# A change to a kernel

A Trainium2 kernel in raw Bass. Each change is traced through the code before it is run; then its result is given, and at the end why.

## The inputs

From the reference program:

~~~python
D_MODEL = 1024
BATCH = 1
SEQ = 1024
DEPTH = 1
CHUNK = 64
HEAD_DIM = 64
SB_HEADS = D_MODEL // 4 // HEAD_DIM
SB_WIDTH = SB_HEADS * HEAD_DIM
SB_BLOCK = 128
LRU_WIDTH = D_MODEL // 2
LRU_BLOCKS = 8
LRU_BLOCK_DIM = LRU_WIDTH // LRU_BLOCKS
LRU_C = 8.0
CONV_WIDTH = 4
SWA_HEADS = D_MODEL // 4 // HEAD_DIM
SWA_KV_HEADS = 2
SWA_GROUP = SWA_HEADS // SWA_KV_HEADS
SWA_WIDTH = SWA_HEADS * HEAD_DIM
SWA_KV_WIDTH = SWA_KV_HEADS * HEAD_DIM
WINDOW = 128
WINDOW_CHUNKS = WINDOW // CHUNK
REL_BUCKETS = 32
REL_MAX_DIST = 128
D_MIX = SB_WIDTH + LRU_WIDTH + SWA_WIDTH
D_IN = 3 * SB_WIDTH + 2 * LRU_WIDTH + SWA_WIDTH + 2 * SWA_KV_WIDTH
D_FF = 4 * D_MODEL
EPS = 1e-6
NEG_INF = -1e30
kernel_name = "hymba_style_sb_rglru_swa_encoder"
_drawn_inputs = setup_inputs
def setup_inputs(seed: int = 0) -> dict:
    key = jax.random.key(seed)
    ks = jax.random.split(key, 20)
    f32 = jnp.float32
    L = DEPTH
    def nrm(k, shape, scale):
        return jax.random.normal(k, shape, f32) * scale
    def gain(k, shape):
        return 1.0 + 0.05 * jax.random.normal(k, shape, f32)
    a0 = jax.random.uniform(ks[10], (L, LRU_WIDTH), f32, 0.9, 0.999)
    return {
        "x": jax.random.normal(ks[0], (BATCH, SEQ, D_MODEL), f32),
        "g_pre_mix": gain(ks[1], (L, D_MODEL)),
        "w_in": nrm(ks[2], (L, D_MODEL, D_IN), D_MODEL ** -0.5),
        "conv_w": nrm(ks[3], (L, CONV_WIDTH, LRU_WIDTH), CONV_WIDTH ** -0.5),
        "conv_b": nrm(ks[4], (L, LRU_WIDTH), 0.01),
        "lru_wa": nrm(ks[5], (L, LRU_BLOCKS, LRU_BLOCK_DIM, LRU_BLOCK_DIM), LRU_BLOCK_DIM ** -0.5),
        "lru_ba": nrm(ks[6], (L, LRU_WIDTH), 0.01),
        "lru_wx": nrm(ks[7], (L, LRU_BLOCKS, LRU_BLOCK_DIM, LRU_BLOCK_DIM), LRU_BLOCK_DIM ** -0.5),
        "lru_bx": nrm(ks[8], (L, LRU_WIDTH), 0.01),
        "lru_lambda": jnp.log(a0) - jnp.log1p(-a0),
        "swa_sinks": nrm(ks[9], (L, SWA_HEADS), 0.5),
        "rel_bias": nrm(ks[11], (REL_BUCKETS, SWA_HEADS), 0.5),
        "g_group": gain(ks[12], (L, D_MIX)),
        "w_out": nrm(ks[13], (L, D_MIX, D_MODEL), D_MIX ** -0.5),
        "g_post_mix": gain(ks[14], (L, D_MODEL)),
        "g_pre_mlp": gain(ks[15], (L, D_MODEL)),
        "w_ff_in": nrm(ks[16], (L, D_MODEL, D_FF), D_MODEL ** -0.5),
        "w_ff_out": nrm(ks[17], (L, D_FF, D_MODEL), D_FF ** -0.5),
        "g_post_mlp": gain(ks[18], (L, D_MODEL)),
    }
def setup_inputs(seed=0):
    import zlib
    import numpy as np
    out = dict(_drawn_inputs(seed))
    spreads = {}
    factors = {'lru_ba': 41.591, 'lru_bx': 29.392, 'swa_sinks': 200.0}
    for name, (base, spread) in spreads.items():
        noise = np.random.default_rng([zlib.crc32(name.encode()), seed]).standard_normal(out[name].shape)
        drawn = base * np.exp(spread * noise) if base else spread * noise
        out[name] = __import__('jax').numpy.asarray(drawn.astype(out[name].dtype))
    for name, factor in factors.items():
        out[name] = (out[name] * factor).astype(out[name].dtype)
    return out
~~~

## The kernel

This version passes the check below. Parts that the changes do not touch are left out, as marked.

~~~python
import math
from contextlib import ExitStack
import numpy as np
import concourse.bass as bass
from concourse import mybir
F32 = mybir.dt.float32
F32R = mybir.dt.float32r
U32 = mybir.dt.uint32
ALU = mybir.AluOpType
ACT = mybir.ActivationFunctionType
AX_X = mybir.AxisListType.X
P = 128
BANK = 512
S = 1024
D = 1024
HEAD = 64
CHUNK = 64
DFF = 4 * D
LRU_TILES = 4
EPS = 1e-6
NEG_INF = -1e30
SIGN = 0x80000000
LRU_C = 8.0
CONV_WIDTH = 4
SCALE = 1.0 / math.sqrt(HEAD)
GELU_C = 2.0 * math.sqrt(2.0 / math.pi)
TOK = S // P
KD = D // P
HALVES = S // BANK
GRANULE = 256
IN_COLS = [768, 1024, 1280, 1536, 0, 256, 512, 1792, 2048]
N_IN = len(IN_COLS)
OUT_K = 4
N_OUT = 4
FF_STEP = 512
N_STEPS = DFF // FF_STEP
G0 = N_IN + N_OUT
REL_BUCKETS = 32
REL_SPAN = 3 * CHUNK - 1
def bucket_onehot():
    starts = [0, 1, 2, 3, 4, 5, 6, 7, 8, 12, 16, 23, 32, 46, 64, 91]
    table = np.zeros((REL_BUCKETS, REL_SPAN + 1), np.float32)
    for m in range(REL_SPAN):
        rel = m - (2 * CHUNK - 1)
        bucket = sum(abs(rel) >= s for s in starts) - 1
        table[bucket + (REL_BUCKETS // 2 if rel > 0 else 0), m] = 1.0
    return table
def encoder_layer(nc, x, g_pre_mix, w_in, conv_w, conv_b, lru_wa, lru_ba, lru_wx, lru_bx,
                  lru_lambda, swa_sinks, rel_bias, g_group, w_out, g_post_mix, g_pre_mlp,
                  w_ff_in, w_ff_out, g_post_mlp, onehot, out):
    h_dram = nc.dram_tensor("h_spill", [S, D], F32, kind="Internal").ap()
    rel_dram = nc.dram_tensor("rel_row", [4, REL_SPAN + 1], F32, kind="Internal").ap()
    with ExitStack() as ctx:
        K = 1024
        base = (nc.sbuf_base + 31) // 32 * 32
        ACT_AT, W_AT, STAGE_AT, Y_AT, X_AT, WORK_AT, CONST_AT = (
            base, base + 64 * K, base + 96 * K, base + 104 * K, base + 136 * K,
            base + 176 * K, base + 200 * K)
        cursor = [CONST_AT]
        def at(name, shape, offset, dt=F32):
            return nc.alloc_sbuf_tensor_at(name, shape, dt, offset=offset)
        def const(name, width):
            t = at(name, [P, width], cursor[0])
            cursor[0] += (4 * width + 31) // 32 * 32
            return t
        def sem(name):
            return ctx.enter_context(nc.semaphore(name))
        act_hi = at("act_hi", [P, KD, S], ACT_AT, F32R)
        act_lo = at("act_lo", [P, KD, S], ACT_AT + 32 * K, F32R)
        vtok = at("vtok", [P, TOK, 256], ACT_AT)
        cvtok = at("cvtok", [P, TOK, P], ACT_AT + 8 * K)
# ... lines 72 to 91 left out
        xr = at("xr", [P, 10, S], X_AT)
        f_hi = at("f_hi", [P, OUT_K, S], X_AT, F32R)
        f_lo = at("f_lo", [P, OUT_K, S], X_AT + 16 * K, F32R)
        relu = at("relu", [P, 2, S], X_AT + 32 * K)
        work = at("work", [P, 6, S], WORK_AT)
# ... lines 97 to 130 left out
        ps = ctx.enter_context(nc.psum_tensor("ps", [P, 8, BANK], F32))
# ... lines 132 to 167 left out
        grp_sq, grp_sum, grp_var, grp_rs0, mix_hi, mix_lo = (
            sem("grp_sq"), sem("grp_sum"), sem("grp_var"), sem("grp_rs0"),
            sem("mix_hi"), sem("mix_lo"))
        y_ready, y_added = sem("y_ready"), sem("y_added")
        xb_loaded = [sem(f"xb_loaded{i}") for i in range(2)]
        rows_loaded, y_scaled, h_ready, h_stored = (
# ... lines 174 to 176 left out
        h_loaded, out_scaled, out_ready, out_stored = (
            sem("h_loaded"), sem("out_scaled"), sem("out_ready"), sem("out_stored"))
        act_step, dve_step, pool_step = sem("act_step"), sem("dve_step"), sem("pool_step")
        f_squared = sem("f_squared")
        block = ctx.enter_context(nc.Block())
        def proj_tile(g, n):
            if g < 4:
                return xr[:, 2 * g + n, :]
            if g < 8:
                return y[:, 2 * (g - 4) + n, :]
            return xr[:, 8 + n, :]
        sq_t = [y[:, 0, :], y[:, 1, :]]
        sk_t = [y[:, 2, :], y[:, 3, :]]
        sv_t = [y[:, 4, :], y[:, 5, :]]
        cq_t = [y[:, 6, :], y[:, 7, :]]
        ck_t, cv_t = xr[:, 8, :], xr[:, 9, :]
        o_t = [work[:, 0, :], work[:, 1, :], *[xr[:, 4 + c, :] for c in range(LRU_TILES)],
               work[:, 2, :], work[:, 3, :]]
        def w_slot(t, slot, kind):
            v = t[:, slot, :]
            return (v.rearrange("p (k n) -> p k n", k=KD) if kind == "in"
                    else v.rearrange("p (k n) -> p k n", k=OUT_K))
        GROUPS = ((2, 3, 4, 5), (6, 7), (0, 1))
        Y0 = 6 * TOK
        N_EARLY = 9
        def bank_out(n):
            return 5 if n < N_EARLY else 4 + n % 4
        def early(s):
            return max(0, N_EARLY * (s - 2) // (len(SB) - 2))
        def banks_out(n):
            return TOK * (n if n <= 2 else 2 * n - 2)
        def tile_copied(g, n):
            return 4 * g + 3 + n
        def slot_free(eng, g, q=None, m=None):
            if q is None:
                if 2 <= g < N_IN + 2:
                    eng.wait_ge(proj_ready, 4 * (g - 1))
                elif g >= N_IN + 2:
                    eng.wait_ge(y_ready, banks_out(g - 1 - N_IN))
            elif m == 1:
                eng.wait_ge(y_ready, Y0 + 16 * q)
            elif m < 4:
                eng.wait_ge(hid_ready, 8 * q + 4 * (m - 1))
            else:
                eng.wait_ge(y_ready, Y0 + 16 * q + 8)
        SB = [(p, half, j, max(0, P * j - BANK * half))
              for p in range(2) for half in range(HALVES)
              for j in reversed(range(4 * (half + 1)))]
        def first_of_chain(s):
            return s == 0 or SB[s][:2] != SB[s - 1][:2]
        def last_of_chain(s):
            return s == len(SB) - 1 or SB[s][:2] != SB[s + 1][:2]
        def chain_of(s):
            return 2 * SB[s][0] + SB[s][1]
        def diagonal(s):
            return SB[s][2] * P >= SB[s][1] * BANK
        def masked(eng, s, raw, on_diagonal):
            if diagonal(s):
                eng.wait_ge(on_diagonal, sum(diagonal(r) for r in range(s + 1)))
            else:
                eng.wait_ge(raw, s + 1)
        def carries(s):
            return sum(not last_of_chain(r) for r in range(s + 1))
        def adds(s):
            return sum(not first_of_chain(r) for r in range(s + 1))
        SPLIT_STEP = next((s for s in range(len(SB)) if early(s) >= TOK), len(SB))
        @block.sync
        def _(sp):
            def half_granule(dst, src, piece, slot):
                if not (isinstance(piece, int) and piece < 2):
                    sp.wait_ge(w_lo_ready, piece - 1)
                sp.dma_start(dst, src).then_inc(stage_loaded[slot], 16)
            def load_in(g, w, col):
                for s in range(2):
                    half_granule(stage[:, s, :].rearrange("p (k n) -> p k n", k=4),
                                 w[BANK * s:BANK * (s + 1), bass.ds(col, GRANULE)]
                                 .rearrange("(k p) n -> p k n", p=P), 2 * g + s, s)
            def load_out(g, w, rows, col):
                for s in range(2):
                    half_granule(stage[:, s, :].rearrange("p (k n) -> p k n", k=2),
                                 w[bass.ds(rows[s], 2 * P), col:col + BANK]
                                 .rearrange("(k p) n -> p k n", p=P), 2 * g + s, s)
            for half in range(2):
                for i in range(4 * half, 4 * half + 4):
                    sp.dma_start(y[:, i, :], x[0, P * i:P * (i + 1), :])\
                        .then_inc(x_loaded[half], 16)
                load_in(half, w_in[0], IN_COLS[half])
            for g in range(2, N_IN):
                load_in(g, w_in[0], IN_COLS[g])
                if g == 2:
# ... lines 267 to 271 left out
            for n in range(2):
                load_out(N_IN + n, w_out[0], (2 * P, 4 * P), 512 * n)
            load_out(N_IN + 2, w_out[0], (6 * P, 0), 0)
            load_out(N_IN + 3, w_out[0], (6 * P, 0), 512)
            sp.wait_ge(expo_ready, len(SB))
            for i in range(4):
                sp.dma_start(x_again[:, i, :], x[0, P * i:P * (i + 1), :])\
# ... lines 279 to 311 left out
        N_CONST_LOADS = 10
        @block.gpsimd
        def _(pool):
            n = [0]
            def after(ins):
                n[0] += 1
                ins.then_inc(pool_step, 1)
                pool.wait_ge(pool_step, n[0])
# ... lines 320 to 341 left out
            def sum_squares(grp, tiles):
                pool.wait_ge(grp_sq, sum(len(x) for x in GROUPS[:grp + 1]))
                while len(tiles) > 1:
                    for a, b in zip(tiles[0::2], tiles[1::2]):
                        ins = nc.gpsimd.tensor_tensor(a, a, b, ALU.add)
                        if len(tiles) > 2:
                            after(ins)
                    tiles = tiles[0::2]
                ins.then_inc(sq_summed, 1)
# ... lines 351 to 356 left out
            def keep_before(t):
                return nc.gpsimd.affine_select(out=t, in_=t, compare_op=ALU.is_gt, fill=0.0,
                                               base=0, pattern=[[0, 2], [1, P]],
                                               channel_multiplier=-1)
            def weights_mask(s):
                if diagonal(s):
                    b, c0 = s % 2, SB[s][3]
                    pool.wait_ge(w_raw, s + 1)
                    keep_before(sb_w[:, b, :, c0:c0 + P]).then_inc(w_masked, 1)
# ... lines 366 to 387 left out
        def _(pe):
            def three_passes(dst, stat, mov, first, last):
                nc.tensor.matmul(dst, stat[0], mov[0], start=first, stop=False)
                nc.tensor.matmul(dst, stat[0], mov[1], start=False, stop=False)
                return nc.tensor.matmul(dst, stat[1], mov[0], start=False, stop=last)
            def turn_inputs(first, half):
                for k in range(KD):
# ... lines 395 to 403 left out
                    for i in range(4):
                        mm = nc.tensor.transpose(ps[:, 4 + t % 4, P * i:P * (i + 1)],
                                                 y[:, 4 * half + i, P * k:P * (k + 1)], ident[:, :])
                    mm.then_inc(xt_ready, 1)
            def feature_major(slot, n, half, last_inc, first=None, g=None):
                whi, wlo = w_slot(w_hi, slot, "in"), w_slot(w_lo, slot, "in")
                for k in range(KD):
# ... lines 411 to 416 left out
                    mm = three_passes(ps[:, 2 * n + half, :],
                                      (whi[:, k, cols], wlo[:, k, cols]),
                                      (act_hi[:, k, toks], act_lo[:, k, toks]),
                                      k == 0, k == KD - 1)
                mm.then_inc(last_inc, 1)
            def first_granule(first, g, inc):
                turn_inputs(first, 0)
# ... lines 424 to 426 left out
                feature_major(g % 2, 0, 1, inc, first, g)
                pe.wait_ge(rstd_ready, 1 if first == 0 else 6)
                if first == 0:
                    pe.wait_ge(tables_ready, 1)
                for i in range(TOK):
                    mm = nc.tensor.matmul(ps[:, 6 + i // 4, P * (i % 4):P * (i % 4 + 1)],
                                          rstd[:, i:i + 1].to_broadcast([P, P]), ident[:, :],
                                          start=True, stop=True)
                mm.then_inc(rs_spread, 1)
                feature_major(g % 2, 1, 1, inc)
            def token_major(slot, a_hi, a_lo, s, ks, bank, first=0, last=OUT_K - 1):
                whi, wlo = w_slot(w_hi, slot, "out"), w_slot(w_lo, slot, "out")
                for k in ks:
                    toks = slice(P * s, P * (s + 1))
                    mm = three_passes(ps[:, bank, :],
                                      (a_hi[:, k, toks], a_lo[:, k, toks]),
                                      (whi[:, k, :], wlo[:, k, :]), k == first, k == last)
                return mm
            pe.wait_ge(flip_ready, 1)
            def gates(c):
                pe.wait_ge(conv_ready, c + 1)
                if c == 0:
                    pe.wait_ge(gate_w_loaded, 16 * 16)
                    pe.wait_ge(band_copied, 1)
                else:
                    pe.wait_ge(gate_sig, 2 * c)
                for m in range(2):
                    for half in range(HALVES):
                        mm = nc.tensor.matmul(ps[:, 4 + 2 * m + half, :], gate_w[:, m, c, :],
                                              work[:, 0, BANK * half:BANK * (half + 1)],
                                              start=True, stop=True)
                mm.then_inc(gates_ready, 1)
            first_granule(0, 0, proj_ready)
            pe.wait_ge(consts_loaded, 16 * N_CONST_LOADS)
            nc.tensor.matmul(ps[0:4, 4, 0:REL_SPAN + 1], rel_c[0:REL_BUCKETS, :], onehot_c,
                             start=True, stop=True).then_inc(rel_summed, 1)
            for g in range(1, N_IN):
                pe.wait_ge(w_lo_ready, 2 * (g + 1))
                for half in range(HALVES):
# ... lines 466 to 475 left out
            def group_sums(grp, bank, squares):
                pe.wait_ge(sq_summed, grp + 1)
                for i in range(TOK):
                    mm = nc.tensor.matmul(ps[:, bank, i:i + 1], squares[:, P * i:P * (i + 1)],
                                          ones[:, :], start=i == 0, stop=True,
                                          skip_group_check=True)
                mm.then_inc(grp_sum, 1)
            def turn_v():
                for i in range(TOK):
                    for a in range(2):
                        mm = nc.tensor.transpose(ps[:, 4 + i // 2, 256 * (i % 2) + P * a:
                                                    256 * (i % 2) + P * (a + 1)],
                                                 sv_t[a][:, P * i:P * (i + 1)], ident[:, :])
                mm.then_inc(v_turned, 1)
                for i in range(TOK):
                    mm = nc.tensor.transpose(ps[:, 2 + i // 4, P * (i % 4):P * (i % 4 + 1)],
                                             cv_t[:, P * i:P * (i + 1)], ident[:, :])
                mm.then_inc(v_turned, 1)
            def window_scores(h):
                kv, qt = h // 2, cq_t[h % 2]
                rows = slice(HEAD * kv, HEAD * (kv + 1))
                b = 2 * (h % 2)
                if h == 0:
                    pe.wait_ge(proj_copied, 4 * N_IN)
                if h == 1:
                    pe.wait_ge(v_copied, 6)
                if h >= 2:
                    pe.wait_ge(win_max, h - 1)
                for c in range(2 * TOK):
                    i, e = divmod(c, 2)
                    lo = max(0, CHUNK * (c - 1))
                    off = P - min(P, CHUNK * (c + 1) - lo)
                    mm = nc.tensor.matmul(
                        ps[CHUNK * e:CHUNK * (e + 1), b + i // 4,
                           P * (i % 4) + off:P * (i % 4 + 1)],
                        qt[rows, CHUNK * c:CHUNK * (c + 1)], ck_t[rows, lo:CHUNK * (c + 1)],
                        start=True, stop=True)
                mm.then_inc(win_scores, 1)
            def window_turn(h):
                pe.wait_ge(win_probs, h + 1)
                if h == 0:
                    pe.wait_ge(grp_var, 1)
                if h >= 1:
                    pe.wait_ge(win_pt, h)
                for i in range(TOK):
                    mm = nc.tensor.transpose(ps[:, 4 + i // 4, P * (i % 4):P * (i % 4 + 1)],
                                             swa_p[:, h % 2, i, :], ident[:, :])
                mm.then_inc(win_turned, 1)
            def window_out(h):
                pe.wait_ge(win_pt, h + 1)
                if h == 0:
                    pe.wait_ge(cv_shifted, 3)
                if h == 2:
                    pe.wait_ge(win_copied, 1)
                kv = h // 2
                for c in range(2 * TOK):
                    i, e = divmod(c, 2)
                    v = cvtok if e else cvshift
                    mm = nc.tensor.matmul(
                        ps[HEAD * (h % 2):HEAD * (h % 2 + 1), 6 + i // 4,
                           P * (i % 4) + CHUNK * e:P * (i % 4) + CHUNK * (e + 1)],
                        v[:, i, HEAD * kv:HEAD * (kv + 1)],
                        swa_pt[:, h % 2, i, CHUNK * e:CHUNK * (e + 1)], start=True, stop=True)
                mm.then_inc(win_out, 1)
            window_scores(0)
            turn_v()
            window_scores(1)
            group_sums(0, 4, xr[:, 0, :])
            for h in range(4):
                window_turn(h)
                if h < 2:
                    window_scores(h + 2)
                window_out(h)
            def scores(s):
                p, half, j, c0 = SB[s]
                if s < 2:
                    pe.wait_ge(win_max, 4)
                else:
                    pe.wait_ge(w_raw, s - 1)
                for a in range(2):
                    rows = slice(HEAD * a, HEAD * (a + 1))
                    mm = nc.tensor.matmul(ps[:, 2 * (s % 2) + a, c0:],
                                          sk_t[p][rows, P * j:P * (j + 1)],
                                          sq_t[p][rows, BANK * half + c0:BANK * (half + 1)],
                                          start=True, stop=False, skip_group_check=True)
                mm.then_inc(z_ready, 1)
            def exponents(s):
                c0 = SB[s][3]
                pe.wait_ge(log_lo, s + 1)
                for a in range(2):
                    for part in (sb_hi, sb_lo):
                        mm = nc.tensor.matmul(ps[:, 2 * (s % 2) + a, c0:], neg_tri[:, :],
                                              part[:, s % 2, a, c0:], start=False,
                                              stop=part is sb_lo, skip_group_check=True)
                mm.then_inc(expo_ready, 1)
            def carry(s):
                c0 = SB[s][3]
                if adds(s):
                    pe.wait_ge(carry_copied, adds(s))
                elif s == 0:
                    pe.wait_ge(win_copied, 2)
                for a in range(2):
                    for part in (sb_hi, sb_lo):
                        mm = nc.tensor.matmul(ps[:, 6 + a, c0:], neg_ones[:, :],
                                              part[:, s % 2, a, c0:],
                                              start=first_of_chain(s) and part is sb_hi,
                                              stop=part is sb_lo, skip_group_check=True)
                mm.then_inc(carry_ready, 1)
            def weighted(s):
                p, half, j, c0 = SB[s]
                masked(pe, s, w_raw, w_masked)
                if first_of_chain(s):
                    if chain_of(s):
                        pe.wait_ge(o_copied, chain_of(s))
                    else:
                        pe.wait_ge(win_pt, 4)
                for a in range(2):
                    mm = nc.tensor.matmul(
                        ps[HEAD * a:HEAD * (a + 1), 4, c0:],
                        vtok[:, j, P * p + HEAD * a:P * p + HEAD * (a + 1)],
                        sb_w[:, s % 2, a, c0:], start=first_of_chain(s),
                        stop=last_of_chain(s), skip_group_check=True)
                mm.then_inc(pv_done, 1)
            def recurrent_out(n):
                g, s = divmod(n, TOK)
                if s == 0:
                    pe.wait_ge(w_lo_ready, 2 * (N_IN + g + 1))
                if n == 0:
                    pe.wait_ge(mix_lo, 4)
                    pe.wait_ge(grp_var, 2)
                elif n < N_EARLY:
                    pe.wait_ge(y_added, n)
                elif n < N_EARLY + 4:
                    if n == N_EARLY:
                        pe.wait_ge(y_added, N_EARLY)
                        pe.wait_ge(carry_copied, adds(len(SB) - 1))
                    if bank_out(n) == 4:
                        pe.wait_ge(o_copied, 4)
                else:
                    pe.wait_ge(y_added, n - 3)
                token_major((N_IN + g) % 2, f_hi, f_lo, s, range(OUT_K), bank_out(n))\
                    .then_inc(y_ready, 1)
            scores(0)
            pe.wait_ge(neg_ready, 2)
            for s in range(len(SB)):
                if s + 1 < len(SB):
                    scores(s + 1)
                exponents(s)
                if not last_of_chain(s):
                    carry(s)
                if s:
                    weighted(s - 1)
                if s == 2:
                    group_sums(1, 5, work[:, 4, :])
                for n in range(early(s), early(s + 1)):
                    recurrent_out(n)
            weighted(len(SB) - 1)
            for n in range(N_EARLY, 2 * TOK):
                recurrent_out(n)
            group_sums(2, 0, work[:, 4, :])
            for g in range(2, N_OUT):
                slot = (N_IN + g) % 2
                pe.wait_ge(w_lo_ready, 2 * (N_IN + g + 1))
                pe.wait_ge(mix_lo, KD)
                for s in range(TOK):
                    n = banks_out(g) + 2 * s
                    for part in range(2):
                        pe.wait_ge(y_added, n + part - 3)
                        token_major(slot, act_hi, act_lo, s, (2 * part, 2 * part + 1),
                                    bank_out(n + part), first=2 * part, last=2 * part + 1)\
                            .then_inc(y_ready, 1)
            def mlp_step(q, first):
                for a in range(2):
                    g = G0 + 4 * q + a
                    if first and a == 0:
                        first_granule(2 * KD, G0, hid_ready)
                        continue
                    pe.wait_ge(w_lo_ready, 2 * (g + 1))
                    for half in range(HALVES):
                        for n in range(2):
                            pe.wait_ge(hid_relu, 4 * q + 2 * a + n - 1)
                            feature_major((G0 + a) % 2, n, half, hid_ready)
                for c in range(2):
                    slot = (G0 + c) % 2
                    g = G0 + 4 * q + 2 + c
                    pe.wait_ge(w_lo_ready, 2 * (g + 1))
                    def bank_free(s):
                        pe.wait_ge(y_added, Y0 + 16 * q + 8 * c + s - 3)
                    if c == 0:
                        for s in range(2):
                            if s == 0:
                                pe.wait_ge(hid_lo, 4 * q + 3)
                            bank_free(s)
                            token_major(slot, f_hi, f_lo, s, range(OUT_K - 1), 4 + s % 4)
                        pe.wait_ge(hid_lo, 4 * q + 4)
                        for s in range(2):
                            token_major(slot, f_hi, f_lo, s, [OUT_K - 1], 4 + s % 4)\
                                .then_inc(y_ready, 1)
                    for s in range(2 if c == 0 else 0, TOK):
                        bank_free(s)
                        token_major(slot, f_hi, f_lo, s, range(OUT_K), 4 + s % 4)\
                            .then_inc(y_ready, 1)
            mlp_step(0, True)
            with pe.Fori(1, N_STEPS) as q:
                mlp_step(q, False)
        @block.scalar
        def _(act):
            n_step = [0]
            def after(ins):
                n_step[0] += 1
                ins.then_inc(act_step, 1)
                act.wait_ge(act_step, n_step[0])
            def split_hi(g, slot, q=None, m=None):
                slot_free(act, g, q, m)
                for s in range(2):
                    act.wait_ge(stage_loaded[s], 16 * (g + 1))
                    nc.scalar.copy(w_hi[:, slot, 1024 * s:1024 * (s + 1)], stage[:, s, :])\
                        .then_inc(w_hi_ready, 1)
            n_squares = [0]
            def squares(i, junk):
                if n_squares[0]:
                    act.wait_ge(sumsq_ready, n_squares[0])
                n_squares[0] += 1
                nc.scalar.activation(junk, y[:, i, :], ACT.Square,
                                     accum_out=sumsq[:, i:i + 1]).then_inc(sumsq_ready, 1)
            def first_rsqrt(cols, ready):
                act.wait_ge(sumsq_ready, n_squares[0])
                if n_squares[0] > TOK:
                    act.wait_ge(rs0_ready, ready - 1)
                    act.wait_ge(rstd_ready, ready - 1)
                after(nc.scalar.activation(ln_var[:, cols], sumsq[:, cols], ACT.Ln,
                                           scale=1.0 / D, bias=eps_c[:, :]))
                nc.scalar.activation(rs0[:, cols], ln_var[:, cols], ACT.Exp, scale=-0.5)\
                    .then_inc(rs0_ready, 1)
            def spread_copy():
                act.wait_ge(rs_spread, spread_copy.n)
                nc.scalar.copy(rs_row[:, :], ps[:, 6:8, :].rearrange("p b n -> p (b n)"))\
                    .then_inc(rs_row_ready, 1)
                spread_copy.n += 1
            spread_copy.n = 1
            def group_rsqrt(grp):
                cols = slice(TOK * grp, TOK * (grp + 1))
                act.wait_ge(grp_var, grp + 1)
                after(nc.scalar.activation(ln_var[:, cols], var[:, cols], ACT.Ln))
                nc.scalar.activation(rs0[:, cols], ln_var[:, cols], ACT.Exp, scale=-0.5)\
                    .then_inc(grp_rs0, 1)
            def round_inputs(first, half, gain):
                for k in range(KD):
                    t = first + KD * half + k
                    act.wait_ge(xt_ready, t + 1)
                    nc.scalar.activation(act_hi[:, k, BANK * half:BANK * (half + 1)],
                                         ps[:, 4 + t % 4, :], ACT.Copy, scale=gain[:, k:k + 1])\
                        .then_inc(u_hi_ready, 1)
# ... lines 729 to 814 left out
            def window_exp(h):
                b = h % 2
                act.wait_ge(win_max, h + 1)
                nc.scalar.activation(swa_p[:, b], swa_p[:, b], ACT.Exp).then_inc(win_exp, 1)
                nc.scalar.activation(sink_e[:, TOK * b:TOK * (b + 1)],
                                     m_row[:, TOK * b:TOK * (b + 1)], ACT.Exp, scale=-1.0,
                                     bias=sink_c[:, h:h + 1]).then_inc(win_exp, 1)
# ... lines 822 to 842 left out
            def weights_exp(s):
                c0 = SB[s][3]
                act.wait_ge(expo_ready, s + 1)
                if s >= 2:
                    act.wait_ge(pv_done, s - 1)
                nc.scalar.activation(sb_w[:, s % 2, :, c0:],
                                     ps[:, 2 * (s % 2):2 * (s % 2) + 2, c0:], ACT.Exp)\
                    .then_inc(w_raw, 1)
            def output_copy(s):
                p, half = SB[s][:2]
                act.wait_ge(pv_done, s + 1)
                nc.scalar.copy(o_t[p][:, BANK * half:BANK * (half + 1)], ps[:, 4, :])\
                    .then_inc(o_copied, 1)
# ... lines 856 to 893 left out
            for j in range(4):
# ... lines 895 to 897 left out
                first_rsqrt(slice(2 * j, 2 * j + 2), 2 + j)
            act.wait_ge(y_ready, Y0)
            round_inputs(2 * KD, 0, g_pre_mlp_c)
            for i in range(TOK):
# ... lines 902 to 906 left out
            def hidden(q, n):
                act.wait_ge(hid_relu, 4 * q + n + 1)
                act.wait_ge(y_ready, Y0 + 16 * q)
                nc.scalar.activation(f_hi[:, n, :], relu[:, n % 2, :], ACT.Square)\
                    .then_inc(hid_hi, 1)
            def mlp_step(q, last):
                g = G0 + 4 * q
                split_hi(g + 1, (G0 + 1) % 2, q, 1)
                hidden(q, 0)
                hidden(q, 1)
                split_hi(g + 2, G0 % 2, q, 2)
                hidden(q, 2)
                hidden(q, 3)
                split_hi(g + 3, (G0 + 1) % 2, q, 3)
                if not last:
                    split_hi(g + 4, G0 % 2, q, 4)
# ... lines 923 to 933 left out
        def _(dve):
            n_step = [0]
            def after(ins):
                n_step[0] += 1
                ins.then_inc(dve_step, 1)
                dve.wait_ge(dve_step, n_step[0])
            def split_lo(g, slot):
                for s in range(2):
                    dve.wait_ge(w_hi_ready, 2 * g + s + 1)
                    cols = slice(1024 * s, 1024 * (s + 1))
                    nc.vector.tensor_tensor(w_lo[:, slot, cols], stage[:, s, :],
                                            w_hi[:, slot, cols].bitcast(F32), ALU.subtract)\
                        .then_inc(w_lo_ready, 1)
            def newton(cols):
                v, r0, t, r = var[:, cols], rs0[:, cols], rs_t[:, cols], rstd[:, cols]
                after(nc.vector.tensor_tensor(t, r0, r0, ALU.mult))
                after(nc.vector.tensor_tensor(t, t, v, ALU.mult))
                after(nc.vector.tensor_scalar(t, t, -0.5, 1.5, ALU.mult, ALU.add))
                return nc.vector.tensor_tensor(r, r0, t, ALU.mult)
            def rsqrt(cols, ready):
                dve.wait_ge(rs0_ready, ready)
                after(nc.vector.tensor_scalar(var[:, cols], sumsq[:, cols], 1.0 / D, EPS,
                                              ALU.mult, ALU.add))
                newton(cols).then_inc(rstd_ready, 1)
                dve.wait_ge(rstd_ready, ready)
            def group_variance(grp, bank):
                cols = slice(TOK * grp, TOK * (grp + 1))
                dve.wait_ge(grp_sum, grp + 1)
                nc.vector.tensor_scalar(var[:, cols], ps[:, bank, 0:TOK],
                                        1.0 / (P * len(GROUPS[grp])), EPS, ALU.mult, ALU.add)\
                    .then_inc(grp_var, 1)
            def group_rsqrt(grp):
                dve.wait_ge(grp_rs0, grp + 1)
                after(newton(slice(TOK * grp, TOK * (grp + 1))))
            def rest_inputs(first, half, gain):
                for k in range(KD):
                    t = first + KD * half + k
                    dve.wait_ge(u_hi_ready, t + 1)
                    toks = slice(BANK * half, BANK * (half + 1))
                    nc.vector.scalar_tensor_tensor(
                        out=act_lo[:, k, toks], in0=ps[:, 4 + t % 4, :], scalar=gain[:, k:k + 1],
                        in1=act_hi[:, k, toks].bitcast(F32), op0=ALU.mult, op1=ALU.subtract)\
                        .then_inc(u_lo_ready, 1)
# ... lines 977 to 999 left out
                def tap(w):
                    return conv_w_c[:, LRU_TILES * w + c:LRU_TILES * w + c + 1]
# ... lines 1002 to 1009 left out
            def recurrent_input(c):
                a, b, cc, dd, e = (work[:, 0, :], xr[:, c, :], work[:, 1, :], work[:, 2, :],
                                   work[:, 3, :])
                dve.wait_ge(gate_sig, 2 * c + 2)
                after(nc.vector.tensor_tensor(cc, cc, a, ALU.mult))
                dve.wait_ge(decay_ready, 2 * c + 2)
                after(nc.vector.tensor_tensor(e, b, b, ALU.mult))
                nc.vector.scalar_tensor_tensor(out=dd, in0=e, scalar=1.0, in1=dd, op0=ALU.add,
                                               op1=ALU.mult).then_inc(one_minus, 1)
            def recurrent_scan(c):
                a, b, cc, dd, poly = (work[:, 0, :], xr[:, c, :], work[:, 1, :], work[:, 2, :],
                                      work[:, 4, :])
                gate = xr[:, 4 + c, :]
                dve.wait_ge(gelu_sig, c + 1)
                nc.vector.tensor_tensor(gate, gate, poly, ALU.mult).then_inc(gelu_used, 1)
                dve.wait_ge(root_ready, c + 1)
                after(nc.vector.tensor_tensor(dd, dd, cc, ALU.mult))
                after(nc.vector.tensor_tensor_scan(a, b, dd, 0.0, ALU.mult, ALU.add))
                dve.wait_ge(gelu_used, c + 1)
                nc.vector.tensor_tensor(gate, gate, a, ALU.mult).then_inc(lru_done, 1)
            def copy_scaled(g, half, n):
                dve.wait_ge(proj_ready, 4 * g + 2 * half + n + 1)
                toks = slice(BANK * half, BANK * (half + 1))
                src = ps[:, 2 * n + half, :]
                scale = SCALE if g in (4, 7) else 1.0
                if g < 7 or g == 8:
                    parts = [(proj_tile(g, n)[:, toks], slice(0, P))]
                else:
                    rows = slice(HEAD * n, HEAD * (n + 1))
                    parts = [(cq_t[0][rows, toks], slice(0, HEAD)),
# ... lines 1040 to 1044 left out
                ins.then_inc(proj_copied, 1)
            for g in range(N_IN):
                recurring = 3 <= g < 3 + LRU_TILES
                copy_scaled(g, 0, 0)
# ... lines 1049 to 1058 left out
            def shift_v():
                dve.wait_ge(v_copied, 6)
                nc.vector.memset(cvshift[0:CHUNK, 0, :], 0.0).then_inc(cv_shifted, 1)
                nc.vector.tensor_copy(cvshift[0:CHUNK, 1:TOK, :], cvtok[CHUNK:P, 0:TOK - 1, :])\
                    .then_inc(cv_shifted, 1)
                nc.vector.tensor_copy(cvshift[CHUNK:P, :, :], cvtok[0:CHUNK, :, :])\
                    .then_inc(cv_shifted, 1)
            def window_max(h):
                b = h % 2
                s = swa_p[:, b]
                m = m_row[:, TOK * b:TOK * (b + 1)]
                dve.wait_ge(win_scores, h + 1)
                if h >= 2:
                    dve.wait_ge(win_turned, h - 1)
                band = bias_band[:, P * h:P * (h + 1)].unsqueeze(1)
                scores = ps[:, 2 * b:2 * b + 2, :].rearrange("p b n -> p (b n)")\
                    .rearrange("p (i k) -> p i k", k=P)
                if h == 0:
                    dve.wait_ge(band_copied, 1)
                nc.vector.memset(s[0:CHUNK, 0, 0:CHUNK], NEG_INF)
                nc.vector.tensor_tensor(s[0:CHUNK, 0, CHUNK:P], scores[0:CHUNK, 0, CHUNK:P],
                                        band[0:CHUNK, 0, CHUNK:P], ALU.add)
                nc.vector.tensor_tensor(s[CHUNK:P, 0, :], scores[CHUNK:P, 0, :],
                                        band[CHUNK:P, 0, :], ALU.add)
                after(nc.vector.tensor_tensor(s[:, 1:, :], scores[:, 1:, :],
                                              band.to_broadcast([P, TOK - 1, P]), ALU.add))
                after(nc.vector.tensor_reduce(m, s, AX_X, ALU.max))
                after(nc.vector.tensor_scalar(m, m, sink_c[:, h:h + 1], None, ALU.max))
                nc.vector.tensor_tensor(s, s, m.unsqueeze(2).to_broadcast([P, TOK, P]),
                                        ALU.subtract).then_inc(win_max, 1)
            def window_norm(h):
                b = h % 2
                s = swa_p[:, b]
                d = den[:, TOK * b:TOK * (b + 1)]
                dve.wait_ge(win_exp, 2 * h + 2)
                after(nc.vector.tensor_reduce(d, s, AX_X, ALU.add))
                after(nc.vector.tensor_tensor(d, d, sink_e[:, TOK * b:TOK * (b + 1)], ALU.add))
                after(nc.vector.reciprocal(d, d))
                nc.vector.tensor_tensor(s, s, d.unsqueeze(2).to_broadcast([P, TOK, P]),
                                        ALU.mult).then_inc(win_probs, 1)
            def rest_group(n, k, hi, lo, at_k):
                dve.wait_ge(mix_hi, n + 1)
                nc.vector.scalar_tensor_tensor(
                    out=lo[:, at_k, :], in0=o_t[k], scalar=g_group_c[:, k:k + 1],
                    in1=hi[:, at_k, :].bitcast(F32), op0=ALU.mult, op1=ALU.subtract)\
                    .then_inc(mix_lo, 1)
            window_max(0)
            shift_v()
            window_max(1)
            group_variance(0, 4)
            for h in range(4):
                window_norm(h)
                if h == 0:
                    group_rsqrt(0)
                if h < 2:
                    window_max(h + 2)
                rest_group(h, h + 2, f_hi, f_lo, h)
            def minus_abs(s):
                c0 = SB[s][3]
                dve.wait_ge(z_ready, s + 1)
                nc.vector.tensor_scalar(sb_e[:, s % 2, :, c0:].bitcast(U32),
                                        ps[:, 2 * (s % 2):2 * (s % 2) + 2, c0:].bitcast(U32),
                                        SIGN, None, ALU.bitwise_or).then_inc(z_abs, 1)
            def recurrent_row(n):
                g, s = divmod(n, TOK)
                dve.wait_ge(y_ready, n + 1)
                dst = (y_early if s < 4 else y)[:, s, BANK * g:BANK * (g + 1)]
                nc.vector.tensor_scalar(dst, ps[:, bank_out(n), :], rstd[:, s:s + 1], None,
                                        ALU.mult).then_inc(y_added, 1)
            minus_abs(0)
            for s in range(len(SB)):
                c0 = SB[s][3]
                dve.wait_ge(sp_ln, s + 1)
                if s >= 2:
                    dve.wait_ge(carry_ready, carries(s - 2))
                    dve.wait_ge(expo_ready, s - 1)
                nc.vector.scalar_tensor_tensor(
                    out=sb_l[:, s % 2, :, c0:], in0=ps[:, 2 * (s % 2):2 * (s % 2) + 2, c0:],
                    scalar=0.0, in1=sb_e[:, s % 2, :, c0:], op0=ALU.max, op1=ALU.add)\
                    .then_inc(log_raw, 1)
                if not first_of_chain(s):
                    c1 = SB[s - 1][3]
                    dve.wait_ge(log_raw, s + 1)
                    dve.wait_ge(carry_copied, adds(s))
                    z = ps[:, 2 * (s % 2):2 * (s % 2) + 2, c1:]
                    nc.vector.tensor_tensor(z, z, sb_carry[:, :, c1:], ALU.add)\
                        .then_inc(carry_added, 1)
                if s + 1 < len(SB):
                    minus_abs(s + 1)
                dve.wait_ge(log_hi, s + 1)
                nc.vector.tensor_tensor(sb_lo[:, s % 2, :, c0:], sb_l[:, s % 2, :, c0:],
                                        sb_hi[:, s % 2, :, c0:].bitcast(F32), ALU.subtract)\
                    .then_inc(log_lo, 1)
                if s:
                    for n in range(early(s - 1), early(s)):
                        recurrent_row(n)
                if s == 3:
                    group_variance(1, 5)
                if s == 5:
                    group_rsqrt(1)
                if s == SPLIT_STEP:
                    split_lo(N_IN + 2, N_IN % 2)
            for i, n in enumerate(range(early(len(SB) - 1), 2 * TOK)):
                recurrent_row(n)
                if i < 4:
                    rest_group(4 + i, (6, 7, 0, 1)[i], act_hi, act_lo, i)
            if SPLIT_STEP == len(SB):
                split_lo(N_IN + 2, N_IN % 2)
            group_variance(2, 0)
            group_rsqrt(2)
            def scaled_row(i, row_g, inc):
                row = y[:, i, :]
                nc.vector.scalar_tensor_tensor(out=row, in0=row, scalar=rstd[:, i:i + 1],
                                               in1=row_g, op0=ALU.mult, op1=ALU.mult)\
                    .then_inc(inc, 1)
            def norm_pair(j, ready, inc):
                rsqrt(slice(2 * j, 2 * j + 2), ready)
                for i in (2 * j, 2 * j + 1):
                    scaled_row(i, work[:, 4, :], inc)
            for g in range(2, N_OUT):
                cols = slice(BANK * (g % 2), BANK * (g % 2 + 1))
                for s in range(TOK):
                    for grp in (1, 2):
                        n = banks_out(g) + 2 * s + grp - 1
                        dve.wait_ge(y_ready, n + 1)
                        if grp == 2 or s >= 4:
                            dve.wait_ge(y_added, n)
                        nc.vector.scalar_tensor_tensor(
                            out=y[:, s, cols], in0=ps[:, bank_out(n), :],
                            scalar=rstd[:, TOK * grp + s:TOK * grp + s + 1],
                            in1=(y_early if grp == 1 and s < 4 else y)[:, s, cols],
                            op0=ALU.mult, op1=ALU.add).then_inc(y_added, 1)
                    if g == 3 and s % 2 and s > 1:
                        if s == 3:
                            dve.wait_ge(rows_loaded, 16)
                        norm_pair(s // 2 - 1, s // 2 + 1, y_scaled)
                if g < N_OUT - 1:
                    split_lo(N_IN + g + 1, (N_IN + g + 1) % 2)
                else:
                    split_lo(G0, G0 % 2)
            norm_pair(3, 5, y_scaled)
# ... lines 1200 to 1204 left out
            def hidden(q, n, start):
                b = n % 2
                dve.wait_ge(hid_ready, 8 * q + 4 * (n // 2) + 3 + n % 2)
                if not (start and n < 2):
                    dve.wait_ge(hid_hi, 4 * q + n - 1)
                    dve.wait_ge(hid_lo, 4 * q + n - 1)
                nc.vector.scalar_tensor_tensor(
                    out=relu[:, b, :], in0=ps[:, 2 * b:2 * b + 2, :].rearrange("p b n -> p (b n)"),
                    scalar=0.0, in1=rs_row[:, :], op0=ALU.max, op1=ALU.mult).then_inc(hid_relu, 1)
                dve.wait_ge(hid_relu, 4 * q + n + 1)
                nc.vector.tensor_tensor(f_sq[:, b, :], relu[:, b, :], relu[:, b, :], ALU.mult)\
                    .then_inc(f_squared, 1)
                dve.wait_ge(f_squared, 4 * q + n + 1)
                dve.wait_ge(hid_hi, 4 * q + n + 1)
                nc.vector.tensor_tensor(f_lo[:, n, :], f_sq[:, b, :],
                                        f_hi[:, n, :].bitcast(F32), ALU.subtract)\
                    .then_inc(hid_lo, 1)
            def add_y(q, c, s, start):
                cols = slice(BANK * c, BANK * (c + 1))
                dve.wait_ge(y_ready, Y0 + 16 * q + 8 * c + s + 1)
                if start:
                    nc.vector.tensor_copy(y[:, s, cols], ps[:, 4 + s % 4, :])\
                        .then_inc(y_added, 1)
                else:
                    nc.vector.tensor_tensor(y[:, s, cols], ps[:, 4 + s % 4, :], y[:, s, cols],
                                            ALU.add).then_inc(y_added, 1)
            def mlp_step(q, start=False, last=False):
# ... lines 1232 to 1243 left out
                for s in range(TOK):
                    add_y(q, 1, s, start)
                    if last and s % 2 and s > 1:
                        norm_pair(s // 2 - 1, 6 + s // 2, out_scaled)
            mlp_step(0, start=True)
# ... lines 1249 to 1253 left out
INPUTS = ["x", "g_pre_mix", "w_in", "conv_w", "conv_b", "lru_wa", "lru_ba", "lru_wx", "lru_bx",
          "lru_lambda", "swa_sinks", "rel_bias", "g_group", "w_out", "g_post_mix", "g_pre_mlp",
          "w_ff_in", "w_ff_out", "g_post_mlp"]
def kernel(**inputs):
# ... lines 1258 to 1261 left out
    for name in [*INPUTS, "onehot"]:
        a = bucket_onehot() if name == "onehot" else np.ascontiguousarray(inputs[name])
        arrays[f"in_{name}"] = a
        args.append(nc.dram_tensor(f"in_{name}", a.shape, mybir.dt.from_np(a.dtype),
                                   kind="ExternalInput").ap())
    out = nc.dram_tensor("out", (1, S, D), F32, kind="ExternalOutput").ap()
# ... lines 1268 to 1271 left out
~~~

## The check

Each version is built for the chip and then run in the instruction-level simulator with its race detector on. The run must end, and the outputs must be finite and agree with the reference within bounds. A version can fail by a data race, a semaphore race, a deadlock, NaN or inf, wrong values, a read of memory that it has not written, or a refusal by the build. The simulator fills memory that was never written with NaN and refuses most reads of bytes that still belong to an earlier tile.

## Change 1, to the kernel above

~~~diff
--- before.py
+++ after.py
@@ -32,6 +32,7 @@
 N_IN = len(IN_COLS)
 OUT_K = 4
 N_OUT = 4
+FILL_BANKS = 13
 FF_STEP = 512
 N_STEPS = DFF // FF_STEP
 G0 = N_IN + N_OUT
@@ -198,11 +199,6 @@
                     else v.rearrange("p (k n) -> p k n", k=OUT_K))
         GROUPS = ((2, 3, 4, 5), (6, 7), (0, 1))
         Y0 = 6 * TOK
-        N_EARLY = 9
-        def bank_out(n):
-            return 5 if n < N_EARLY else 4 + n % 4
-        def early(s):
-            return max(0, N_EARLY * (s - 2) // (len(SB) - 2))
         def banks_out(n):
             return TOK * (n if n <= 2 else 2 * n - 2)
         def tile_copied(g, n):
@@ -239,6 +235,25 @@
             return sum(not last_of_chain(r) for r in range(s + 1))
         def adds(s):
             return sum(not first_of_chain(r) for r in range(s + 1))
+        FILL = [([], []) for _ in SB]
+        FILL_FROM = 3
+        N_EARLY = 0
+        k = 0
+        for s in range(FILL_FROM, len(SB)):
+            for slot in range(2):
+                for _ in range(2 if slot == 0 or s % 3 else 1):
+                    if slot and k == 0 or N_EARLY == FILL_BANKS:
+                        break
+                    FILL[s][slot].append((N_EARLY, k))
+                    k = (k + 1) % OUT_K
+                    if k == 0:
+                        N_EARLY += 1
+                        break
+        assert k == 0
+        def bank_out(n):
+            return 5 if n < N_EARLY else 4 + n % 4
+        def early(s):
+            return sum(k == OUT_K - 1 for slots in FILL[:s] for slot in slots for _, k in slot)
         SPLIT_STEP = next((s for s in range(len(SB)) if early(s) >= TOK), len(SB))
         @block.sync
         def _(sp):
@@ -541,11 +556,12 @@
             turn_v()
             window_scores(1)
             group_sums(0, 4, xr[:, 0, :])
+            window_scores(2)
             for h in range(4):
                 window_turn(h)
-                if h < 2:
-                    window_scores(h + 2)
                 window_out(h)
+                if h == 0:
+                    window_scores(3)
             def scores(s):
                 p, half, j, c0 = SB[s]
                 if s < 2:
@@ -596,11 +612,13 @@
                         sb_w[:, s % 2, a, c0:], start=first_of_chain(s),
                         stop=last_of_chain(s), skip_group_check=True)
                 mm.then_inc(pv_done, 1)
-            def recurrent_out(n):
+            def recurrent_out(n, ks=range(OUT_K)):
                 g, s = divmod(n, TOK)
-                if s == 0:
+                if s == 0 and ks[0] == 0:
                     pe.wait_ge(w_lo_ready, 2 * (N_IN + g + 1))
-                if n == 0:
+                if ks[0]:
+                    pass
+                elif n == 0:
                     pe.wait_ge(mix_lo, 4)
                     pe.wait_ge(grp_var, 2)
                 elif n < N_EARLY:
@@ -613,13 +631,16 @@
                         pe.wait_ge(o_copied, 4)
                 else:
                     pe.wait_ge(y_added, n - 3)
-                token_major((N_IN + g) % 2, f_hi, f_lo, s, range(OUT_K), bank_out(n))\
-                    .then_inc(y_ready, 1)
+                mm = token_major((N_IN + g) % 2, f_hi, f_lo, s, ks, bank_out(n))
+                if ks[-1] == OUT_K - 1:
+                    mm.then_inc(y_ready, 1)
             scores(0)
             pe.wait_ge(neg_ready, 2)
             for s in range(len(SB)):
                 if s + 1 < len(SB):
                     scores(s + 1)
+                for n, k in FILL[s][0]:
+                    recurrent_out(n, [k])
                 exponents(s)
                 if not last_of_chain(s):
                     carry(s)
@@ -627,8 +648,8 @@
                     weighted(s - 1)
                 if s == 2:
                     group_sums(1, 5, work[:, 4, :])
-                for n in range(early(s), early(s + 1)):
-                    recurrent_out(n)
+                for n, k in FILL[s][1]:
+                    recurrent_out(n, [k])
             weighted(len(SB) - 1)
             for n in range(N_EARLY, 2 * TOK):
                 recurrent_out(n)
@@ -1106,12 +1127,14 @@
             shift_v()
             window_max(1)
             group_variance(0, 4)
-            for h in range(4):
+            window_norm(0)
+            group_rsqrt(0)
+            window_norm(1)
+            for h in range(2, 4):
+                window_max(h)
+                rest_group(h - 2, h, f_hi, f_lo, h - 2)
+            for h in range(2, 4):
                 window_norm(h)
-                if h == 0:
-                    group_rsqrt(0)
-                if h < 2:
-                    window_max(h + 2)
                 rest_group(h, h + 2, f_hi, f_lo, h)
             def minus_abs(s):
                 c0 = SB[s][3]
@@ -1143,25 +1166,27 @@
                     z = ps[:, 2 * (s % 2):2 * (s % 2) + 2, c1:]
                     nc.vector.tensor_tensor(z, z, sb_carry[:, :, c1:], ALU.add)\
                         .then_inc(carry_added, 1)
+                for n in range(early(s - 1) if s else 0, early(s)):
+                    recurrent_row(n)
                 if s + 1 < len(SB):
                     minus_abs(s + 1)
                 dve.wait_ge(log_hi, s + 1)
                 nc.vector.tensor_tensor(sb_lo[:, s % 2, :, c0:], sb_l[:, s % 2, :, c0:],
                                         sb_hi[:, s % 2, :, c0:].bitcast(F32), ALU.subtract)\
                     .then_inc(log_lo, 1)
-                if s:
-                    for n in range(early(s - 1), early(s)):
-                        recurrent_row(n)
                 if s == 3:
                     group_variance(1, 5)
                 if s == 5:
                     group_rsqrt(1)
                 if s == SPLIT_STEP:
                     split_lo(N_IN + 2, N_IN % 2)
-            for i, n in enumerate(range(early(len(SB) - 1), 2 * TOK)):
+            left = list(range(early(len(SB) - 1), 2 * TOK))
+            for i, k in enumerate((6, 7, 0, 1)):
+                if left:
+                    recurrent_row(left.pop(0))
+                rest_group(4 + i, k, act_hi, act_lo, i)
+            for n in left:
                 recurrent_row(n)
-                if i < 4:
-                    rest_group(4 + i, (6, 7, 0, 1)[i], act_hi, act_lo, i)
             if SPLIT_STEP == len(SB):
                 split_lo(N_IN + 2, N_IN % 2)
             group_variance(2, 0)
~~~

### Trace

1. Hunks in order.
- `FILL_BANKS = 13` is a new constant.
- The old `N_EARLY = 9`, `bank_out` and `early` are removed.
- The `FILL` table is built. `N_EARLY`, `bank_out`, `early` and so `SPLIT_STEP` derive from it.
- PE window: `window_scores(2)` (banks 0-1) moves before `window_turn(0)`, and `window_scores(3)` (banks 2-3) moves after `window_out(0)`.
- `recurrent_out` takes `ks` and splits the bank 5 accumulation; `y_ready` is incremented on the last k only.
- The PE chain loop has fill slots before `exponents` and after `weighted`.
- DVE window order: both `window_norm` 0 and 1 now precede `window_max(2)`.
- DVE chain loop: `recurrent_row` moves ahead of `minus_abs(s + 1)`.
- DVE tail: `left` is interleaved with `rest_group(4..7)`.

2. Table by hand. SB has 2*(4+8) = 24 entries.
- s=3: slot 0 gives (0,0),(0,1); slot 1 (3%3=0, one trip) gives (0,2).
- s=4: slot 0 gives (0,3), N_EARLY=1; slot 1 breaks on k==0.
- s=5: (1,0),(1,1) and (1,2),(1,3), N_EARLY=2.

The period is three steps for two tiles. Tile 7 ends at s=14 slot 1, tile 8 at s=16, tile 11 at s=20, and tile 12 at s=22 slot 0. N_EARLY is then 13 and k is 0, so `assert k == 0` holds. s=23 is empty. A tile starts only in slot 0, at the step after the previous tile ended.

3. Is the window order on PE still safe in PSUM? `window_scores(2)` waits `win_max` >= 1, which `window_max(0)` gives after its reads of banks 0-1. `group_sums(0, 4)` is in bank 4, so no bank is shared. `window_scores(3)` waits `win_max` >= 2. Banks 2-3 also held the cv turns, and `window_scores(1)` had already waited `v_copied` 6.

4. Can DVE and PE wait on each other there? DVE runs norm 0, rsqrt 0, norm 1, max 2, rest 0, max 3, rest 1, norm 2. Norm 1 needs `win_exp` 4, whose source needs `win_max` 2, already given. `window_max(2)` needs `win_scores` 3 (PE, before any turn) and `win_turned` 1 (`window_turn(0)`, which needs `win_probs` 1 and `grp_var` 1, both earlier on DVE). `window_max(3)` needs `win_scores` 4, after `window_out(0)`, and `win_turned` 2, after `win_probs` 2, which norm 1 gives. The printed waits hold no cycle. The ACT order of exps, `win_pt` and `mix_hi` is left out; norm 1 moves earlier and asks only for exp 1.

5. Buffer reuse by the b=0 and b=1 slots. `window_max(2)` overwrites `swa_p[:, 0]` after `win_turned` 1. It overwrites `m_row` b=0 after norm 0 waited `win_exp` 2, so ACT's sink read is over. `window_max(3)` has the same through `win_turned` 2 and `win_exp` 4. `sink_e` b=0 is rewritten by exp 2, which waits `win_max` 3, later on DVE than norm 0's chained read.

6. First fill, s=3 slot 0. `recurrent_out(0, [0])` waits `w_lo_ready` 20, `mix_lo` 4 and `grp_var` 2, before `exponents(3)`. Does `grp_var` 2 depend on `exponents(3)`? DVE gives it at its s=3 after `log_lo` 4. That pass needs `carry_copied` 3 (from `carry(2)`), `expo_ready` 2, and `z_ready` 5 from `scores(4)`, which PE issues before the fill with `w_raw` 3. `grp_sum` 2 comes from PE s=2. There is no cycle. `mix_lo` 4 precedes the loop. The printed DVE code from the window on holds no split before granule 11, so granules 9 and 10 lie ahead of it.

7. Middle trip. PE s=5 slot 0 starts tile 1 and waits `y_added` 1. DVE s=5 does `range(early(4), early(5))` = row 0, waiting `y_ready` 1 from PE s=4 slot 0. Before that row DVE needs z of step 5 and `carry(4)` if not last of chain, all from PE s=4 or earlier. For a tile ended in slot 1, as tile 1 at s=5, row 1 at DVE s=6 needs PE to pass `exponents(5)` (`log_lo` 6, given at DVE s=5) and `weighted(4)` (`w_raw` 5 or its mask). `scores(6)` already needs `w_raw` 5, and DVE s=6 stands on `scores(6)`. The mask is Pool's, its loop left out; nothing printed ties it to `minus_abs` or `log_lo` of the same step.

8. Does the split accumulation survive? k=0 has start=True in bank 5, the later k start=False, and k=3 stop. `first_mm` clears bits only in its own 2 KiB bank, as the Trainium skill's PSUM page states. Between pieces PE writes banks 0-3 (scores, exponents), 4 (weighted) and 6-7 (carry). `group_sums(1, 5)` is at s=2, and its read is closed by `grp_var` 2. So bank 5 keeps its bits. Tile n starts after `y_added` n, so DVE never reads bank 5 during a PE write there.

9. Destinations. Rows 0-3 and 8-11 go to `y_early`; rows 4-7 and 12 go to `y[:, 4..7]`, which is sv and cq, last read by `turn_v` and `window_scores(3)`. The live sq/sk tiles `y[:, 0..3]` are untouched. `y_early`'s address is left out. Rows 8-11 now write its second column halves inside the loop; its first halves were already written there.

10. `SPLIT_STEP`. early(15)=8, so it is 15 instead of 22. DVE at s=15 has done row 7, so `y_ready` 8 closes all reads of `w_lo` slot 1. ACT's split waits `banks_out(1)` = 8, given at PE s=14 slot 1, one step earlier, the same distance as before (tile 7 at s=21, split at 22). Tile 8 uses slot 0 with `w_lo_ready` 22. ACT's call site is left out.

11. Tail tiles 13, 14, 15 use banks 5, 6, 7. Tile 13 waits `y_added` 13 and all `carry_copied`. The wait `o_copied` 4 sits under `bank_out(n) == 4`, and no remaining n below 16 meets it. So does n=16, bank 4 at g=2, overwrite the last `output_copy` source? Before it PE waits `mix_lo` KD = 8. The eighth is `rest_group(7)` with k=1, which reads `o_t[1]`, the tile that last `output_copy` writes, after `mix_hi` 8. PE also passed `sq_summed` 3 over group (0, 1). A rounded `o_t[1]` can only follow the finished copy, so the read of bank 4 is over. The lost wait is implied.

12. DVE tail. `left` = [13, 14, 15], since row 12 is done at DVE s=23. Row 13, rest 4, row 14, rest 5, row 15, rest 6, rest 7: each rest now follows a higher `y_ready` than before (14 against 9), so its `act_lo` writes are better protected. PE reaches tiles 14 and 15 without waiting on any rest. n=17 waits `y_added` 14 for bank 5 and n=18 waits 15. `y_ready` totals 16+32 = 48 = Y0.

13. Weighing. The riskiest access is n=16 into bank 4 without `o_copied` 4; `pe.wait_ge(mix_lo, KD)` closes it. What is left is unseen ACT and Pool order and the address of `y_early`. No printed line gives a fault, so the forecast is that the version should pass.

Verdict before the run: it passes the check (chance of passing: 82 in 100).

### Result

The version passed the check.

## Why change 1 passed

A near version deadlocked:

~~~text
DeadlockException: Deadlock detected!
simulate(): machine quiescent with 7 timeline(s) still parked — deadlock:
  The program has branches, so an instruction said to be still to come may never run.
  Core 0: PE is stuck at I-2337 (EventSemaphore, just before kernel.py:405): mix_lo (Sem175) is 7 and must be >= 8. Everything found on this core that adds to it has run; DVE I-5097 (TensorScalarPtr, kernel.py:1122) is the last in program order.
  Core 0: SP is stuck at I-177 (EventSemaphore, just before kernel.py:298): mix_lo (Sem175) is 7 and must be >= 8. Everything found on this core that adds to it has run; DVE I-5097 (TensorScalarPtr, kernel.py:1122) is the last in program order.
[cut]
~~~

From that version to this one:

~~~diff
--- before.py
+++ after.py
@@ -1181,8 +1181,11 @@
                 if s == SPLIT_STEP:
                     split_lo(N_IN + 2, N_IN % 2)
-            for i, n in enumerate(range(early(len(SB) - 1), 2 * TOK)):
+            left = list(range(early(len(SB) - 1), 2 * TOK))
+            for i, k in enumerate((6, 7, 0, 1)):
+                if left:
+                    recurrent_row(left.pop(0))
+                rest_group(4 + i, k, act_hi, act_lo, i)
+            for n in left:
                 recurrent_row(n)
-                if i < 4:
-                    rest_group(4 + i, (6, 7, 0, 1)[i], act_hi, act_lo, i)
             if SPLIT_STEP == len(SB):
                 split_lo(N_IN + 2, N_IN % 2)
~~~

The weak spot is the DVE tail, where the length of one list could decide how many `rest_group` calls run. In this version 13 row tiles finish inside the chain loop. So `early(len(SB) - 1)` is 13, and only rows 13, 14 and 15 remain.

The near version looped over those three rows and called `rest_group` under `if i < 4`. It ran three calls, i = 0, 1, 2. With the four from the window part, `mix_lo` ends at 7. The message says exactly that: `mix_lo (Sem175) is 7 and must be >= 8`, with every increment already run and PE and SP parked. On PE this fits `pe.wait_ge(mix_lo, KD)`, KD being 8; SP's line is left out.

The passing version loops over `(6, 7, 0, 1)` and takes a row only `if left:`. So rests 4 to 7 always run, the last without a row, and `mix_lo` reaches 8.

The kernel before the change used the near version's loop. There `early(23)` was 9*21//22 = 8, so eight rows remained, i ran to 7, and the guard `if i < 4` let all four rests run. Raising the tile count removed that margin.

The deciding rule comes from the code and the message: a wait for 8 needs eight increments on every path.

The trace in hindsight. The forecast was right. Step 12 decided it: `left` = [13, 14, 15], with rests 4 to 7 listed one by one, the last two after row 15. It did not add `mix_lo` up to 8, though step 11 relied on that value, and step 13 ranked the bank 4 access as riskier than the rest count.

Steps 4, 7, 9 and 10 left ACT order, the Pool mask loop, the address of `y_early` and ACT's split call open. Step 11 inferred ACT's order behind `mix_hi`. The pass settles these for the simulator only; a chip was not run.

To carry over. When a change moves iterations out of a loop that also carries a fixed number of other calls, count the trips that remain and compare the total increments with the largest wait on that semaphore.
